# A change to a kernel

A Trainium2 kernel in raw Bass. Each change is traced through the code before it is run; then its result is given, and at the end why.

## The inputs

From the reference program:

~~~python
D_MODEL = 1024
BATCH = 1
SEQ = 512
DEPTH = 2
CHUNK = 64
N_MIXERS = 3
DEEPNORM_ALPHA = (2 * DEPTH) ** 0.25
DEEPNORM_BETA = (8 * DEPTH) ** -0.25
LN_EPS = 1e-5
RMS_EPS = 1e-6
NEG_INF = -1e30
GLA_HEADS = 4
GLA_DK = D_MODEL // 2 // GLA_HEADS
GLA_DV = D_MODEL // GLA_HEADS
GLA_GATE_RANK = 16
GLA_TAU = 16.0
GLA_HK = GLA_HEADS * GLA_DK
GLA_HV = GLA_HEADS * GLA_DV
RPA_HEADS = 16
RPA_HEAD_DIM = D_MODEL // RPA_HEADS
RPA_LEFT_CHUNKS = 8
RPA_BAND = (RPA_LEFT_CHUNKS + 1) * CHUNK
RPA_MAX_REL = 128
MLA_HEADS = 8
MLA_NOPE = 128
MLA_ROPE = 64
MLA_V = 128
MLA_Q_RANK = 384
MLA_KV_RANK = 256
MLA_QK = MLA_NOPE + MLA_ROPE
ROPE_BASE = 10000.0
Q_BLOCK = 128
FFN_HIDDEN = -(-8 * D_MODEL // (3 * 256)) * 256
N_GLA = len(range(0, DEPTH, N_MIXERS))
N_RPA = len(range(1, DEPTH, N_MIXERS))
N_MLA = len(range(2, DEPTH, N_MIXERS))
kernel_name = "hybrid_gla_chunkrel_mla_deepnorm"
_drawn_inputs = setup_inputs
def setup_inputs(seed: int = 0) -> dict:
    key = jax.random.key(seed)
    ks = jax.random.split(key, 20)
    D = D_MODEL
    gla_cols = 2 * GLA_HK + 2 * GLA_HV + GLA_GATE_RANK
    mla_cols = MLA_Q_RANK + MLA_KV_RANK + MLA_ROPE
    return {
        "x": jax.random.normal(ks[0], (BATCH, SEQ, D), jnp.float32),
        "gla_w_in": _w(ks[1], (N_GLA, D, gla_cols), D),
        "gla_w_gate_up": _w(ks[2], (N_GLA, GLA_GATE_RANK, GLA_HK), GLA_GATE_RANK),
        "gla_b_gate": 0.1 * jax.random.normal(ks[3], (N_GLA, GLA_HK), jnp.float32),
        "gla_norm_g": 1.0 + 0.02 * jax.random.normal(ks[4], (N_GLA, GLA_HV), jnp.float32),
        "gla_w_out": _w(ks[5], (N_GLA, GLA_HV, D), GLA_HV, DEEPNORM_BETA),
        "rpa_w_in": _w(ks[6], (N_RPA, D, 3 * D), D),
        "rpa_rel_bias": 0.5 * jax.random.normal(ks[7], (N_RPA, RPA_HEADS, 2 * RPA_MAX_REL + 1), jnp.float32),
        "rpa_w_out": _w(ks[8], (N_RPA, D, D), D, DEEPNORM_BETA),
        "mla_w_in": _w(ks[9], (N_MLA, D, mla_cols), D),
        "mla_q_norm_g": 1.0 + 0.02 * jax.random.normal(ks[10], (N_MLA, MLA_Q_RANK), jnp.float32),
        "mla_kv_norm_g": 1.0 + 0.02 * jax.random.normal(ks[11], (N_MLA, MLA_KV_RANK), jnp.float32),
        "mla_w_uq": _w(ks[12], (N_MLA, MLA_Q_RANK, MLA_HEADS * MLA_QK), MLA_Q_RANK),
        "mla_w_ukv": _w(ks[13], (N_MLA, MLA_KV_RANK, MLA_HEADS * (MLA_NOPE + MLA_V)), MLA_KV_RANK),
        "mla_w_out": _w(ks[14], (N_MLA, MLA_HEADS * MLA_V, D), MLA_HEADS * MLA_V, DEEPNORM_BETA),
        "ffn_w_in": _w(ks[15], (DEPTH, D, 2 * FFN_HIDDEN), D),
        "ffn_w_out": _w(ks[16], (DEPTH, FFN_HIDDEN, D), FFN_HIDDEN, DEEPNORM_BETA),
        "ln_g": 1.0 + 0.02 * jax.random.normal(ks[17], (DEPTH, 2, D), jnp.float32),
        "ln_b": 0.02 * jax.random.normal(ks[18], (DEPTH, 2, D), jnp.float32),
    }
def setup_inputs(seed=0):
    import zlib
    import numpy as np
    out = dict(_drawn_inputs(seed))
    spreads = {}
    factors = {'gla_b_gate': 6.384, 'gla_norm_g': 8.0, 'rpa_rel_bias': 2.886}
    for name, (base, spread) in spreads.items():
        noise = np.random.default_rng([zlib.crc32(name.encode()), seed]).standard_normal(out[name].shape)
        drawn = base * np.exp(spread * noise) if base else spread * noise
        out[name] = __import__('jax').numpy.asarray(drawn.astype(out[name].dtype))
    for name, factor in factors.items():
        out[name] = (out[name] * factor).astype(out[name].dtype)
    return out
~~~

## The kernel

This version passes the check below. Parts that the changes do not touch are left out, as marked.

~~~python
from contextlib import ExitStack
import numpy as np
import concourse.bass as bass
from concourse import mybir
F32 = mybir.dt.float32
F32R = mybir.dt.float32r
I32 = mybir.dt.int32
ALU = mybir.AluOpType
ACT = mybir.ActivationFunctionType
AX = mybir.AxisListType
P = 128
D_MODEL = 1024
SEQ = 512
DEPTH = 2
CHUNK = 64
ALPHA = (2 * DEPTH) ** 0.25
LN_EPS = 1e-5
ROOT_D = 1024 ** -0.5
NEG_INF = -1e30
KD = D_MODEL // P
TILES = SEQ // P
HALF = 512
CHUNKS = SEQ // CHUNK
GLA_HEADS = 4
GLA_DK = D_MODEL // 2 // GLA_HEADS
GLA_DV = D_MODEL // GLA_HEADS
# ... lines 27 to 32 left out
RPA_D = D_MODEL // RPA_HEADS
# ... lines 34 to 36 left out
FFN = -(-8 * D_MODEL // (3 * 256)) * 256
# ... lines 38 to 68 left out
def build_program(nc, a):
    ctx = ExitStack()
    with ctx:
# ... lines 72 to 74 left out
        def sb(name, shape, dt=F32):
            size = 4
            for s in shape[1:]:
                size *= s
            at = place[0]
            place[0] += (size + 31) // 32 * 32
            return sb_at(name, shape, dt, at)
        def sem(name):
            return ctx.enter_context(nc.semaphore(name))
        raw = sb("raw", [P, RAWS, 2, SLAB])
        w_hi = sb("w_hi", [P, RING, SLAB], F32R)
        w_lo = sb("w_lo", [P, RING, SLAB], F32R)
        t_hi = sb("t_hi", [P, KD, SEQ], F32R)
        t_lo = sb("t_lo", [P, KD, SEQ], F32R)
        h = sb("h", [P, TILES, D_MODEL])
        gb_at = place[0]
        ln_gb = sb("ln_gb", [P, 2, D_MODEL])
        region = place[0]
        a_hi = sb("a_hi", [P, KF, SEQ], F32R)
        a_lo = sb("a_lo", [P, KF, SEQ], F32R)
        region_end = place[0]
        gate_at = place[0]
        gate_s = sb("gate_s", [P, 2, SEQ])
        prod_at = place[0]
        prod = sb("prod", [P, 2, SEQ])
        prod_end = place[0]
        ident = sb("ident", [P, P])
        causal = sb("causal", [P, GLA_HEADS, P])
        minus_half = sb("minus_half", [P, GLA_HEADS])
        half_sum = sb("half_sum", [P, TILES, 2])
        neg_mean = sb("neg_mean", [P, TILES])
        mean = sb("mean", [P, TILES])
        variance = sb("variance", [P, TILES])
        var_eps = sb("var_eps", [P, TILES])
        rstd = sb("rstd", [P, TILES])
        bn_o = sb("bn_o", [P, TILES, GLA_HEADS, 6])
        mv_o = sb("mv_o", [P, TILES, GLA_HEADS, 2])
        var_eps_o = sb("var_eps_o", [P, TILES, GLA_HEADS])
        rstd_o = sb("rstd_o", [P, TILES, GLA_HEADS])
        shift_o = sb("shift_o", [P, TILES, GLA_HEADS])
        ends = sb("ends", [P, GLA_HEADS, TILES - 1])
        decay = sb("decay", [P, GLA_HEADS, TILES - 1])
        b_gate = sb("b_gate", [P, GLA_HEADS])
        far_bias = sb("far_bias", [P, RPA_HEADS])
        UNITS = RPA_HEADS * TILES
        PAIR_UNITS = 2 * TILES
# ... lines 121 to 126 stand in the diff
                size = 4
                for s in shape[1:]:
                    size *= s
                t = sb_at(name, shape, dt, at[0])
                at[0] += size
                assert at[0] <= end, name
                return t
            return get, at
        KB = 1024
        early_places = {FFN_IN[0]: [(24, 28), (32, 36), (8, 12), (16, 20)],
                        RPA_V: [(44 + 8 * j, 48 + 8 * j) for j in range(TAIL)],
                        FFN_IN[1]: [(32, 36), (40, 44), (76, 80), (68, 72)]}
        w_early = {b + j: [sb_at(f"early{i}_{j}_{part}", [P, SLAB], F32R, region + at * KB) for part, at in enumerate(places)]
                   for i, b in enumerate(EARLY) for j, places in enumerate(early_places[b])}
        def w_parts(n, cols):
            if n in w_early:
                return w_early[n][0][:, cols], w_early[n][1][:, cols]
            return w_hi[:, n % RING, cols], w_lo[:, n % RING, cols]
        get, at = carve(region, region_end)
        g_v = get("g_v", [P, TILES, D_MODEL])
# ... lines 147 to 150 left out
        g_rg = get("g_rg", [P, TILES, D_MODEL])
        on_at = at[0]
        g_on = get("g_on", [P, TILES, D_MODEL])
# ... lines 154 to 170 left out
        norm_g = sb_at("norm_g", [P, D_MODEL], F32, gate_at)
        keep = sb_at("keep", [P, SEQ], F32, prod_at)
        squared = sb_at("squared", [P, D_MODEL], F32, gate_at)
        centred = sb_at("centred", [P, D_MODEL], F32, prod_at)
# ... lines 175 to 187 left out
        bank = [ctx.enter_context(nc.psum_tensor(f"bank{i}", [P, HALF], F32)) for i in range(8)]
# ... lines 189 to 194 left out
        slab_done = sem("slab_done")
# ... lines 196 to 206 left out
        out_full = sem("out_full")
        acc_done = [sem(f"acc_done{n}") for n in range(4)]
        mean_done = [sem(f"mean_done{n}") for n in range(4)]
        squares = [sem(f"squares{n}") for n in range(4)]
        rstd_done = [sem(f"rstd_done{n}") for n in range(4)]
        normed = [sem(f"normed{n}") for n in range(4)]
# ... lines 213 to 264 left out
        k_lo_done = sem("k_lo_done")
        q_hi_done = sem("q_hi_done")
        q_lo_done = sem("q_lo_done")
        s_done = sem("s_done")
        exp_done = sem("exp_done")
        v_lo_done = sem("v_lo_done")
        inverted = sem("inverted")
        inv_spread = sem("inv_spread")
        inv_turned = sem("inv_turned")
        o_scaled = sem("o_scaled")
        p_turned = sem("p_turned")
        p_hi = sem("p_hi")
        p_lo = sem("p_lo")
        pv_done = sem("pv_done")
        o_half = sem("o_half")
        o_summed = sem("o_summed")
# ... lines 281 to 288 stand in the diff
        GLA_O_BANKS = [(2, 3), (0, 1), (2, 3), (0, 1)]
        GLA_U_BANKS = (6, 7)
        MIDDLE = P // 2 - 1
        KE_TOKENS = SEQ - P
        FIRST = [(True, 0, slice(0, HALF)), (False, 0, slice(0, SEQ)),
                 (True, 1, slice(HALF, SLAB)), (False, 1, slice(0, SEQ))]
        GATE_BANKS, UP_BANKS = [(6, 7), (0, 1)], [(2, 3), (2, 3)]
        V_HEADS = HALF // RPA_D
        RPA_V_BANKS = [4, 5, 0, 1, 2, 3, 6, 7]
        def own_half(hd):
            return slice(hd * RPA_D, (hd + 1) * RPA_D)
        def other_half(hd):
            return own_half(1 - hd)
        def unit(s):
            return s // PAIR_UNITS, s % PAIR_UNITS // 2, s % 2
        def weight_blocks(s):
            _, t, hd = unit(s)
            if hd == 0:
                return slice(t + 1, t + 1 + 5 * t + 1, 5)
            return slice(15 - 5 * t, 15 + t + 1, 6)
        def key_blocks(hd, j):
            return slice(6 * j + 1, 5 * j + 5) if hd == 0 else slice(15 - 5 * j, 19 - 6 * j)
        @block.sync
        def _(sp):
            def load_pair(pair, slot):
                sp.dma_start(raw[:, slot, :, :], a["stream"][pair]).then_inc(raw_full[slot], 16)
            for i, (of_slab, j, cols) in enumerate(FIRST):
                if of_slab:
                    sp.dma_start(raw[:, 0, 0, cols], a["stream"][0][:, 0, cols]).then_inc(first_full[i], 16)
            sp.dma_start(raw[:, 0, 1, :], a["stream"][0][:, 1, :]).then_inc(raw_full[0], 16)
            load_pair(1, 1)
            sp.dma_start(wg_raw[:, :, :], a["w_gate_down"]).then_inc(small_full, 16)
            sp.dma_start(w_up[:, :], a["w_gate_up"]).then_inc(small_full, 16)
            sp.dma_start(b_gate[:, :], a["b_gate"]).then_inc(small_full, 16)
            with sp.Fori(1, SLABS // (2 * RAWS)) as i:
                for slot in range(RAWS):
                    sp.wait_ge(hi_done, i * (2 * RAWS) + (2 * slot + 2 - 2 * RAWS))
                    sp.wait_ge(lo_done, i * (2 * RAWS) + (2 * slot + 2 - 2 * RAWS))
                    load_pair(i * RAWS + slot, slot)
            for t in range(TILES - 1):
                sp.wait_ge(normed[3], t + 1)
# ... lines 330 to 338 stand in the diff
                if n >= SLABS:
                    return
                pair = place_of(n) // 2
                more = 0 if i is None else i
                act.wait_ge(raw_full[pair % RAWS], more * 16 + 16 * (pair // RAWS + 1))
                before = n - 2 * RING if early_of(n - RING) is not None and first else n - RING
                if early_of(n) is not None:
                    if n < RPA_V:
                        act.wait_ge(inter_done, TILES - 1)
                    elif n < RPA_KQ:
                        act.wait_ge(slab_done, FFN_OUT[0] + 4 * early_of(n) + 4)
                    else:
                        if early_of(n) == 0:
                            act.wait_ge(s_done, UNITS - PAIR_UNITS)
                        elif early_of(n) == 1:
                            act.wait_ge(s_done, UNITS)
# ... lines 355 to 358 left out
                elif n >= RING:
                    act.wait_ge(slab_done, more * RING + (before + 1))
                nc.scalar.activation(w_parts(n, slice(0, SLAB))[0], raw[:, pair % RAWS, n % 2, :],
                                     ACT.Copy).then_inc(hi_done, 2 if n == 1 else 1)
            def turned_high(which, t, banks):
                for half in range(2):
                    act.wait_ge(turned[which], 2 * t + half + 1)
                    nc.scalar.activation(
                        t_hi[:, 4 * half:4 * half + 4, t * P:(t + 1) * P],
                        bank[banks[t][half]][:, :].rearrange("p (k c) -> p k c", k=4),
                        ACT.Copy).then_inc(turned_hi[which], 1)
            def load_gb(n):
                if n > 0:
                    act.wait_ge(normed[n - 1], TILES)
                act.dma_start(ln_gb[:, :, :], a["ln_gb"][n].partition_broadcast(P)).then_inc(gb_full, 16)
            def token_major(which, n0, bank_of, copy_out):
                for half in range(2):
                    for k in range(KD // 2):
                        n = n0 + half * (KD // 2) + k
                        split_hi(n + RING)
                    for t in range(TILES):
                        if t < TILES - 1:
                            act.wait_ge(tok_done[which], half * (TILES - 1) + t + 1)
                        else:
                            act.wait_ge(slab_done, n0 + (half + 1) * (KD // 2))
                        copy_out(half, t, bank[bank_of(half, t)]).then_inc(tok_out[which], 1)
            def out_projection(n0, slabs, ln):
                banks = LN_BANKS[ln]
                for k in range(slabs - TAIL):
                    if ln == 1 and k == slabs - 2 * TAIL:
                        for j in range(TAIL):
                            split_hi(n0 + slabs + j)
                    split_hi(n0 + k + RING)
                def square(t):
                    act.wait_ge(mean_done[ln], t + 1)
# ... lines 394 to 401 stand in the diff
                turned_high(ln, 0, banks)
                square(2)
                turned_high(ln, 1, banks)
                square(3)
                turned_high(ln, 2, banks)
                turned_high(ln, 3, banks)
            def feed_forward(f, n0):
                def body(i, first):
                    for c in range(2):
                        act.wait_ge(slab_done, i * RING + (n0 + 2 * c + 1))
                        if not first:
                            act.wait_ge(prod_done[f], i * 2 + (c - 1))
                        nc.scalar.activation(gate_s[:, c, :], bank[GATE_BANKS[f][c]][:, :], ACT.Silu).then_inc(silu_done[f], 1)
                        split_hi(n0 + 2 * c + RING, i, first)
                        split_hi(n0 + 2 * c + 1 + RING, i, first)
                        act.wait_ge(prod_done[f], i * 2 + (c + 1))
                        nc.scalar.activation(a_hi[:, bass.ds(i * 2 + c, 1), :], prod[:, bass.ds(c, 1), :],
# ... lines 419 to 422 left out
            for i, (of_slab, j, cols) in enumerate(FIRST):
                if not of_slab:
                    act.dma_start(x_t[:, j, cols], a["x_t"][:, j, cols]).then_inc(first_full[i], 16)
            for i in range(3):
                act.dma_start(x_t[:, 2 * i + 2:2 * i + 4, :], a["x_t"][:, 2 * i + 2:2 * i + 4, :]).then_inc(x_full[i], 16)
            for i, (of_slab, j, cols) in enumerate(FIRST):
                act.wait_ge(first_full[i], 16)
                if of_slab:
                    nc.scalar.activation(w_hi[:, 0, cols], raw[:, 0, 0, cols], ACT.Copy).then_inc(first_hi, 1)
                else:
                    nc.scalar.activation(t_hi[:, j, cols], x_t[:, j, cols], ACT.Copy).then_inc(first_hi, 1)
            act.wait_ge(first_hi, len(FIRST))
            for i in range(3):
                split_hi(i + 1)
                act.wait_ge(x_full[i], 16)
                chunks = slice(2 * i + 2, 2 * i + 4)
# ... lines 439 to 444 left out
            token_major(0, GLA_V, lambda half, t: 4 * half + t, lambda half, t, b: nc.scalar.activation(
                g_v[:, t, half * HALF:(half + 1) * HALF], b[:, :], ACT.Copy))
# ... lines 447 to 455 left out
            for hd in range(GLA_HEADS):
                act.wait_ge(up_done, hd + 1)
                nc.scalar.activation(g_e[:, hd, :], bank[hd][:, :], ACT.Abs, bias=b_gate[:, hd:hd + 1]).then_inc(abs_done, 1)
            act.wait_ge(abs_done, GLA_HEADS)
            nc.scalar.activation(g_e[:, :, :], g_e[:, :, :], ACT.Exp, scale=-1.0).then_inc(act_step, 1)
            act.wait_ge(act_step, 1)
            nc.scalar.activation(g_e[:, :, :], g_e[:, :, :], ACT.Ln, bias=1.0).then_inc(log_done, 1)
            split_hi(GLA_R + RING)
            act.wait_ge(centred_cum, 1)
            nc.scalar.activation(g_q[:, :, :], g_e[:, :, :], ACT.Exp, scale=1.0 / GLA_TAU).then_inc(exps_done, 1)
            split_hi(GLA_R + 1 + RING)
            nc.scalar.activation(g_ki[:, :, :], g_e[:, :, :], ACT.Exp, scale=-1.0 / GLA_TAU).then_inc(exps_done, 1)
            act.wait_ge(ends_done, 1)
            nc.scalar.activation(decay[:, :, :], ends[:, :, :], ACT.Exp, scale=1.0 / GLA_TAU).then_inc(exps_done, 1)
            act.wait_ge(rest_done, 1)
            nc.scalar.activation(g_ke[:, :, 0:KE_TOKENS], g_c[:, :, 0:KE_TOKENS], ACT.Exp, scale=1.0 / GLA_TAU).then_inc(exps_done, 1)
            for half in range(2):
# ... lines 473 to 476 left out
                for t in range(TILES):
                    if t < TILES - 1:
                        act.wait_ge(tok_done[1], half * (TILES - 1) + t + 1)
                    else:
                        act.wait_ge(slab_done, GLA_R + (half + 1) * (KD // 2))
                    nc.scalar.activation(g_rg[:, t, half * HALF:(half + 1) * HALF],
# ... lines 483 to 490 left out
            def normalise_o(t):
                act.wait_ge(shift_done, t + 1)
                for hd in range(GLA_HEADS):
# ... lines 494 to 497 left out
                    last = nc.scalar.activation(g_on[:, t, hd * GLA_DV:(hd + 1) * GLA_DV], o, ACT.Identity,
                                                bias=shift_o[:, t, hd:hd + 1], scale=rstd_o[:, t, hd:hd + 1])
                last.then_inc(o_out, 1)
            def copy_o(t):
# ... lines 502 to 505 left out
                for half in range(2):
                    nc.scalar.activation(g_on[:, t, half * HALF:(half + 1) * HALF], bank[GLA_O_BANKS[t][half]][:, :],
# ... lines 508 to 541 left out
            def k_high(p):
                act.wait_ge(slab_done, RPA_KQ + 2 * p + 1)
# ... lines 544 to 546 left out
            def q_high(p):
                act.wait_ge(slab_done, RPA_KQ + 2 * p + 2)
                if p >= 2:
                    act.wait_ge(s_done, PAIR_UNITS * (p - 1))
                nc.scalar.activation(r_qk[p % 2]["q_hi"][:, :], bank[1][:, :], ACT.Copy, scale=-(RPA_D ** -0.5)).then_inc(q_hi_done, 1)
            def head_half(hd):
# ... lines 553 to 555 left out
                own, other = own_half(hd % 2), other_half(hd % 2)
                nc.scalar.activation(r_half[own, :], bank[6 + hd % 2][other, :], ACT.Copy).then_inc(o_half, 1)
# ... lines 558 to 575 left out
            def pair_high(p):
                if p == 0:
                    act.wait_ge(slab_done, RPA_OUT)
                act.wait_ge(o_scaled, p + 1)
                nc.scalar.activation(t_hi[:, p, :], r_o[p][:, :], ACT.Copy).then_inc(o_hi, 1)
            def exponents(s):
# ... lines 582 to 585 left out
                nc.scalar.activation(r_p[:, s % 4, 0:(t + 1) * P], bank[2 + hd][:, 0:(t + 1) * P], ACT.Exp,
                                     bias=neg_max[:, s:s + 1], scale=-1.0, accum_out=row_sum[:, s:s + 1]).then_inc(exp_done, 1)
# ... lines 588 to 595 left out
            act.wait_ge(normed[1], TILES)
# ... lines 597 to 647 left out
        def _(pool):
            steps = [0]
            def own(ins):
                steps[0] += 1
                ins.then_inc(pool_step, 1)
                pool.wait_ge(pool_step, steps[0])
            def split_lo(n, i=None):
                if n >= SLABS:
                    return
                more = 0 if i is None else i
                place = place_of(n)
                hi, lo = w_parts(n, slice(0, SLAB))
                pool.wait_ge(hi_done, more * RING + (place + 1))
                nc.gpsimd.tensor_tensor(lo, raw[:, place // 2 % RAWS, n % 2, :], hi.bitcast(F32), ALU.subtract
                                        ).then_inc(lo_done, 2 if n == 1 else 1)
            def out_projection(n0, slabs, ln):
                for k in range(slabs - TAIL):
                    if k == slabs - 2 * TAIL and ln == 1:
                        for j in range(TAIL):
                            split_lo(n0 + slabs + j)
# ... lines 668 to 673 stand in the diff
                with pool.Fori(0, KF // 2) as i:
                    for c in range(RING):
                        split_lo(n0 + c + RING, i)
            nc.gpsimd.memset(ident[:, :], 0.0).then_inc(consts, 1)
            nc.gpsimd.memset(causal[:, :, :], 1.0).then_inc(consts, 1)
            nc.gpsimd.memset(minus_half[:, :], -0.5).then_inc(consts, 1)
            nc.gpsimd.memset(keep[:, :], 1.0).then_inc(consts, 1)
            pool.wait_ge(consts, 4)
            nc.gpsimd.affine_select(out=ident[:, :], in_=ident[:, :], compare_op=ALU.not_equal, fill=1.0, base=0,
                                    pattern=[[-1, P]], channel_multiplier=1).then_inc(consts, 1)
            nc.gpsimd.affine_select(out=causal[:, :, :], in_=causal[:, :, :], compare_op=ALU.is_ge, fill=0.0, base=0,
                                    pattern=[[0, GLA_HEADS], [1, P]], channel_multiplier=-1).then_inc(consts, 1)
            pool.wait_ge(consts, 6)
            nc.gpsimd.memset(keep[:, :].rearrange("p (t i) -> p t i", i=P)[:, :, 0:1], 0.0).then_inc(consts, 1)
            pool.wait_ge(lo_done, RING)
            for n in range(GLA_V, GLA_R):
                split_lo(n + RING)
            pool.wait_ge(norm_full, 16)
            for half in range(2):
                for k in range(KD // 2):
                    split_lo(GLA_R + half * (KD // 2) + k + RING)
                for t in range(TILES):
                    cols = slice(half * HALF, (half + 1) * HALF)
                    pool.wait_ge(tok_out[1], half * TILES + t + 1)
                    nc.gpsimd.tensor_tensor(g_rg[:, t, cols], g_rg[:, t, cols], norm_g[:, cols], ALU.mult).then_inc(rg_done, 1)
            for n in range(GLA_QK, GLA_OUT):
                split_lo(n + RING)
            for t in range(TILES):
                pool.wait_ge(o_stats, t + 1)
                own(nc.gpsimd.tensor_scalar(var_eps_o[:, t, :], mv_o[:, t, :, 1], LN_EPS, None, ALU.add))
                nc.gpsimd.tensor_tensor(rstd_o[:, t, :], var_eps_o[:, t, :], minus_half[:, :], ALU.pow).then_inc(o_rstd, 1)
# ... lines 705 to 711 left out
            def bias_relative(p):
                pool.wait_ge(bias_full[p % 2], 32 * (p // 2 + 1))
                for hd in range(2):
                    own(nc.gpsimd.tensor_scalar(r_b[:, p % 2, hd, 2 * P:], r_b[:, p % 2, hd, 2 * P:],
                                                far_bias[:, 2 * p + hd:2 * p + hd + 1], -1.0, ALU.subtract, ALU.mult))
                nc.gpsimd.memset(r_b[0:CHUNK, p % 2, :, 3 * P + CHUNK:], -NEG_INF).then_inc(bias_ready, 1)
            pool.wait_ge(slab_done, RPA_V)
# ... lines 719 to 729 left out
            for p in range(RPA_PAIRS - 1):
                pool.wait_ge(o_hi, p + 1)
                nc.gpsimd.tensor_tensor(t_lo[:, p, :], r_o[p][:, :], t_hi[:, p, :].bitcast(F32), ALU.subtract).then_inc(o_lo, 1)
# ... lines 733 to 743 left out
        def _(dve):
            steps = [0]
            def own(ins):
                steps[0] += 1
                ins.then_inc(dve_step, 1)
                dve.wait_ge(dve_step, steps[0])
            def turned_low(which, t, banks):
                for half in range(2):
                    dve.wait_ge(turned_hi[which], 2 * t + half + 1)
                    nc.vector.tensor_tensor(
                        t_lo[:, 4 * half:4 * half + 4, t * P:(t + 1) * P],
                        bank[banks[t][half]][:, :].rearrange("p (k c) -> p k c", k=4),
                        t_hi[:, 4 * half:4 * half + 4, t * P:(t + 1) * P].bitcast(F32),
                        ALU.subtract).then_inc(turned_lo[which], 1)
            def layer_norm(ln, n_end):
                banks = LN_BANKS[ln]
                def add_half(t, half):
                    if t == TILES - 1 and half == 1:
                        dve.wait_ge(slab_done, n_end)
                    else:
                        dve.wait_ge(acc_done[ln], t + 1)
                    cols = slice(half * HALF, (half + 1) * HALF)
                    own(nc.vector.scalar_tensor_tensor(out=h[:, t, cols], in0=h[:, t, cols], scalar=ALPHA,
                                                       in1=bank[banks[t][half]][:, :], op0=ALU.mult, op1=ALU.add,
                                                       accum_out=half_sum[:, t, half:half + 1]))
                def means(t):
                    nc.vector.tensor_scalar(neg_mean[:, t:t + 1], half_sum[:, t, 0:1], half_sum[:, t, 1:2], -ROOT_D / D_MODEL,
                                            ALU.add, ALU.mult).then_inc(mean_done[ln], 1)
                    own(nc.vector.tensor_scalar(mean[:, t:t + 1], half_sum[:, t, 0:1], half_sum[:, t, 1:2], 1.0 / D_MODEL,
                                                ALU.add, ALU.mult))
                def centre(t):
                    add_half(t, 0)
                    add_half(t, 1)
                    means(t)
                    if t == 0:
                        dve.wait_ge(gb_full, 16 * (ln + 1))
                    else:
                        dve.wait_ge(normed[ln], t)
                    own(nc.vector.scalar_tensor_tensor(out=centred[:, :], in0=h[:, t, :], scalar=mean[:, t:t + 1],
                                                       in1=ln_gb[:, 0, :], op0=ALU.subtract, op1=ALU.mult))
                def scale(t, parts=1):
                    dve.wait_ge(rstd_done[ln], t + 1)
                    for part in range(parts):
                        cols = slice(part * D_MODEL // parts, (part + 1) * D_MODEL // parts)
                        nc.vector.scalar_tensor_tensor(out=h[:, t, cols], in0=centred[:, cols], scalar=rstd[:, t:t + 1],
                                                       in1=ln_gb[:, 1, cols], op0=ALU.mult, op1=ALU.add).then_inc(normed[ln], 1)
                if ln == 0:
                    dve.wait_ge(h_full, 16)
                if ln < 3:
                    centre(0)
                    scale(0)
                    centre(1)
                    scale(1)
                    turned_low(ln, 0, banks)
                    centre(2)
                    turned_low(ln, 1, banks)
                    scale(2)
                    centre(3)
                    scale(3)
# ... lines 803 to 811 stand in the diff
                        dve.wait_ge(slab_done, i * RING + (n0 + 2 * c + 2))
                        dve.wait_ge(silu_done[f], i * 2 + (c + 1))
                        nc.vector.tensor_tensor(prod[:, c, :], gate_s[:, c, :], bank[UP_BANKS[f][c]][:, :], ALU.mult).then_inc(prod_done[f], 1)
                        dve.wait_ge(a_hi_done[f], i * 2 + (c + 1))
                        nc.vector.tensor_tensor(a_lo[:, bass.ds(i * 2 + c, 1), :], prod[:, bass.ds(c, 1), :],
                                                a_hi[:, bass.ds(i * 2 + c, 1), :].bitcast(F32), ALU.subtract).then_inc(a_lo_done[f], 1)
                body(0)
                with dve.Fori(1, KF // 2) as i:
                    body(i)
            nc.vector.memset(g_am[:, :, :], 0.0).then_inc(am_zeroed, 1)
            for i, (of_slab, j, cols) in enumerate(FIRST):
                dve.wait_ge(first_hi, i + 1)
                if of_slab:
                    nc.vector.tensor_tensor(w_lo[:, 0, cols], raw[:, 0, 0, cols], w_hi[:, 0, cols].bitcast(F32),
                                            ALU.subtract).then_inc(first_lo, 1)
                else:
                    nc.vector.tensor_tensor(t_lo[:, j, cols], x_t[:, j, cols], t_hi[:, j, cols].bitcast(F32),
                                            ALU.subtract).then_inc(first_lo, 1)
            for i in range(3):
                n = i + 1
                dve.wait_ge(hi_done, n + 1)
                nc.vector.tensor_tensor(w_lo[:, n, :], raw[:, n // 2, n % 2, :], w_hi[:, n, :].bitcast(F32),
                                        ALU.subtract).then_inc(lo_done, 2 if n == 1 else 1)
                dve.wait_ge(x_hi, i + 1)
                chunks = slice(2 * i + 2, 2 * i + 4)
                nc.vector.tensor_tensor(t_lo[:, chunks, :], x_t[:, chunks, :], t_hi[:, chunks, :].bitcast(F32),
                                        ALU.subtract).then_inc(x_lo, 1)
# ... lines 839 to 843 left out
            nc.vector.tensor_tensor(wg[:, :, LOW:LOW + GLA_RANK], wg_raw[:, :, :], wg[:, :, 0:GLA_RANK].bitcast(F32),
                                    ALU.subtract).then_inc(wg_lo_done, 1)
            dve.wait_ge(up_hi_done, 2)
            for group in (1, 3):
                nc.vector.tensor_tensor(up_rows[group * LOW:group * LOW + GLA_RANK, :], w_up[:, :],
                                        up_rows[0:GLA_RANK, :].bitcast(F32), ALU.subtract).then_inc(up_lo_done, 1)
            dve.wait_ge(low_part, 1)
            nc.vector.tensor_tensor(g_part[0:GLA_RANK, :], bank[0][LOW:LOW + GLA_RANK, :], g_part[LOW:LOW + GLA_RANK, :],
                                    ALU.add).then_inc(low_sum, 1)
            dve.wait_ge(low_sum, 1)
            dve.wait_ge(low_hi_done, 2)
            for group in (2, 3):
                nc.vector.tensor_tensor(low_rows[group * LOW:group * LOW + GLA_RANK, :], g_part[0:GLA_RANK, :],
                                        low_rows[0:GLA_RANK, :].bitcast(F32), ALU.subtract).then_inc(low_lo_done, 1)
            for hd in range(GLA_HEADS):
# ... lines 859 to 862 left out
                nc.vector.tensor_scalar(g_c[:, hd, :], bank[hd][:, :], b_gate[:, hd:hd + 1], 0.0, ALU.add, ALU.min).then_inc(min_done, 1)
            dve.wait_ge(min_done, GLA_HEADS)
            dve.wait_ge(log_done, 1)
            own(nc.vector.tensor_tensor(g_c[:, :, :], g_c[:, :, :], g_e[:, :, :], ALU.subtract))
            dve.wait_ge(consts, 7)
            for hd in range(GLA_HEADS):
                nc.vector.tensor_tensor_scan(g_c[:, hd, :], keep[:, :], g_c[:, hd, :], 0.0, ALU.mult, ALU.add).then_inc(cum_done, 1)
            dve.wait_ge(cum_done, GLA_HEADS)
            cum = g_c[:, :, :].rearrange("p h (t i) -> p (h t) i", i=P)
            nc.vector.tensor_tensor(g_e[:, :, :].rearrange("p h (t i) -> p (h t) i", i=P), cum,
                                    cum[:, :, MIDDLE:MIDDLE + 1].to_broadcast([P, GLA_HEADS * TILES, P]),
                                    ALU.subtract).then_inc(centred_cum, 1)
            dve.wait_ge(centred_cum, 1)
            nc.vector.tensor_tensor(ends[:, :, :], g_e[:, :, :].rearrange("p h (t i) -> p h t i", i=P)[:, :, 0:TILES - 1, P - 1],
                                    g_c[:, :, :].rearrange("p h (t i) -> p h t i", i=P)[:, :, 1:TILES, MIDDLE],
                                    ALU.add).then_inc(ends_done, 1)
            dve.wait_ge(ends_done, 1)
            for hd in range(GLA_HEADS):
                last = nc.vector.tensor_tensor(g_c[:, hd, 0:KE_TOKENS].rearrange("p (t i) -> p t i", i=P),
                                               ends[:, hd, :].unsqueeze(2).to_broadcast([P, TILES - 1, P]),
                                               g_e[:, hd, 0:KE_TOKENS].rearrange("p (t i) -> p t i", i=P), ALU.subtract)
            last.then_inc(rest_done, 1)
            dve.wait_ge(exps_done, 4)
            for hd in range(GLA_HEADS):
                b_q, b_k = bank[4 + 2 * (hd % 2)], bank[5 + 2 * (hd % 2)]
                dve.wait_ge(slab_done, GLA_QK + 2 * hd + 1)
                nc.vector.scalar_tensor_tensor(out=g_q[:, hd, :], in0=b_q[:, :], scalar=GLA_DK ** -0.5, in1=g_q[:, hd, :],
                                               op0=ALU.mult, op1=ALU.mult).then_inc(qk_scaled, 1)
                dve.wait_ge(slab_done, GLA_QK + 2 * hd + 2)
                nc.vector.tensor_tensor(g_ke[:, hd, 0:KE_TOKENS], b_k[:, 0:KE_TOKENS], g_ke[:, hd, 0:KE_TOKENS],
                                        ALU.mult).then_inc(qk_scaled, 1)
                nc.vector.tensor_tensor(g_ki[:, hd, :], b_k[:, :], g_ki[:, hd, :], ALU.mult).then_inc(qk_scaled, 1)
# ... lines 895 to 900 left out
            def update_state(t):
# ... lines 902 to 906 left out
                for hd in range(GLA_HEADS):
# ... lines 908 to 911 left out
                    else:
                        last = nc.vector.scalar_tensor_tensor(out=new, in0=g_state[:, t % 2, hd, :], scalar=decay[:, hd, t:t + 1],
                                                              in1=upd, op0=ALU.mult, op1=ALU.add)
# ... lines 915 to 917 left out
            def gate_o(t):
# ... lines 919 to 921 left out
                nc.vector.tensor_tensor(g_on[:, t, :], g_on[:, t, :], g_rg[:, t, :], ALU.mult).then_inc(y_done, 1)
            def stats_o(t):
# ... lines 924 to 933 left out
                own(last)
# ... lines 935 to 937 left out
            def shift_of(t):
                dve.wait_ge(o_stats, t + 1)
                dve.wait_ge(o_rstd, t + 1)
                nc.vector.scalar_tensor_tensor(out=shift_o[:, t, :], in0=mv_o[:, t, :, 0], scalar=-1.0,
                                               in1=rstd_o[:, t, :], op0=ALU.mult, op1=ALU.mult).then_inc(shift_done, 1)
# ... lines 943 to 968 left out
            def k_low(p):
                dve.wait_ge(k_hi_done, p + 1)
                nc.vector.tensor_tensor(r_qk[p % 2]["k_lo"][:, :], bank[0][:, :], r_qk[p % 2]["k_hi"][:, :].bitcast(F32),
                                        ALU.subtract).then_inc(k_lo_done, 1)
            def q_low(p):
                dve.wait_ge(q_hi_done, p + 1)
                nc.vector.scalar_tensor_tensor(out=r_qk[p % 2]["q_lo"][:, :], in0=bank[1][:, :], scalar=-(RPA_D ** -0.5),
                                               in1=r_qk[p % 2]["q_hi"][:, :].bitcast(F32),
                                               op0=ALU.mult, op1=ALU.subtract).then_inc(q_lo_done, 1)
            def bias_and_max(s):
# ... lines 979 to 984 left out
                nc.vector.tensor_tensor_reduce(out=blk, in0=blk, in1=r_b[:, p % 2, hd, SEQ - keys:], scale=1.0, scalar=-NEG_INF,
                                               op0=ALU.add, op1=ALU.min, accum_out=neg_max[:, s:s + 1]).then_inc(s_biased, 1)
            def invert_sums(p):
                units = slice(p * PAIR_UNITS, (p + 1) * PAIR_UNITS)
                dve.wait_ge(exp_done, (p + 1) * PAIR_UNITS)
                nc.vector.reciprocal(inv_sum[:, units], row_sum[:, units]).then_inc(inverted, 1)
            def weights_low(s):
                _, t, hd = unit(s)
                dve.wait_ge(p_hi, s + 1)
                nc.vector.tensor_tensor(pt_lo[:, weight_blocks(s), :],
                                        bank[4 + hd][:, 0:(t + 1) * P].rearrange("p (j c) -> p j c", c=P),
                                        pt_hi[:, weight_blocks(s), :].bitcast(F32), ALU.subtract).then_inc(p_lo, 1)
            def head_sum(hd):
                rows = own_half(hd % 2)
                dve.wait_ge(o_half, hd + 1)
                nc.vector.tensor_tensor(r_o[hd // 2][rows, :], bank[6 + hd % 2][rows, :], r_half[rows, :],
                                        ALU.add).then_inc(o_summed, 1)
            def scale_heads(p):
                dve.wait_ge(o_summed, 2 * p + 2)
                dve.wait_ge(inv_turned, p + 1)
                nc.vector.tensor_tensor(r_o[p][:, :], r_o[p][:, :], bank[6][:, :], ALU.mult).then_inc(o_scaled, 1)
            def last_pair_low():
                dve.wait_ge(o_hi, RPA_PAIRS)
                nc.vector.tensor_tensor(t_lo[:, RPA_PAIRS - 1, :], r_o[RPA_PAIRS - 1][:, :],
                                        t_hi[:, RPA_PAIRS - 1, :].bitcast(F32), ALU.subtract).then_inc(last_lo, 1)
            for half in range(2):
                for t in range(TILES):
                    heads = slice(V_HEADS * half, V_HEADS * (half + 1))
                    dve.wait_ge(tok_out[2], half * TILES + t + 1)
                    nc.vector.tensor_tensor(r_v[:, t, heads, 1, :],
                                            bank[RPA_V_BANKS[4 * half + t]][:, :].rearrange("p (h d) -> p h d", d=RPA_D),
                                            r_v[:, t, heads, 0, :].bitcast(F32), ALU.subtract).then_inc(v_lo_done, 1)
# ... lines 1017 to 1048 left out
        def _(pe):
# ... lines 1050 to 1053 left out
            def columns_piece(n, b, ks, toks=slice(0, SEQ)):
                for k in ks:
                    last = three(bank[b][:, toks], *w_parts(n, slice(k * P, (k + 1) * P)), t_hi[:, k, toks], t_lo[:, k, toks],
                                 k == 0, k == KD - 1)
                return last
            def token_major(which, n0, bank_of, free=None, behind_ln=None, beside=None):
                def part(half, kk, t, js=range(2)):
                    n = n0 + half * (KD // 2) + kk
                    for j in js:
                        k = 2 * kk + j
                        toks = slice(t * P, (t + 1) * P)
                        cols = slice(j * HALF, (j + 1) * HALF)
                        last = three(bank[bank_of(half, t)][:, :], t_hi[:, k, toks], t_lo[:, k, toks],
                                     *w_parts(n, cols), k == 0, k == KD - 1)
# ... lines 1068 to 1070 left out
                for half in range(2):
                    groups = [(0, 1), (2, 3)] if half == 0 and behind_ln is not None else [(0, 1, 2, 3)]
                    for g, tiles in enumerate(groups):
                        for kk in range(KD // 2):
                            n = n0 + half * (KD // 2) + kk
                            if which == 0 and n == n0:
# ... lines 1077 to 1081 left out
                                last.then_inc(slab_done, 1)
                                continue
# ... lines 1084 to 1093 left out
                            if g == len(groups) - 1:
                                last.then_inc(slab_done, 1)
# ... lines 1096 to 1099 left out
            def turn(which, t, src, banks):
                for half in range(2):
                    for k in range(4):
                        last = nc.tensor.transpose(bank[banks[t][half]][:, k * P:(k + 1) * P],
                                                   src[:, t, (4 * half + k) * P:(4 * half + k + 1) * P], ident[:, :])
                    last.then_inc(turned[which], 1)
            def turn_normed(ln, t):
                pe.wait_ge(normed[ln], t + 1)
                turn(ln, t, h, LN_BANKS[ln])
            def out_part(n0, slabs, l_hi, l_lo, ln, k, t, halves=range(2)):
                toks = slice(t * P, (t + 1) * P)
                for half in halves:
                    cols = slice(half * HALF, (half + 1) * HALF)
                    last = three(bank[LN_BANKS[ln][t][half]][:, :], l_hi[:, k, toks], l_lo[:, k, toks],
                                 *w_parts(n0 + k, cols), k == 0, k == slabs - 1)
                return last
            def out_projection(n0, slabs, l_hi, l_lo, ln, ready, free, first=None, beside=None, early=False):
# ... lines 1117 to 1119 left out
                for g, tiles in enumerate(groups):
                    for k in range(slabs - TAIL):
# ... lines 1122 to 1124 left out
                        for t in tiles:
                            if early and t == 0:
                                continue
# ... lines 1128 to 1130 left out
                        if g == len(groups) - 1:
                            last.then_inc(slab_done, 1)
                        else:
                            beside(g, k)
                for t in range(TILES):
                    halves = [(0,), (1,)] if t == TILES - 1 else [(0, 1)]
                    for cols in halves:
                        for k in range(slabs - TAIL, slabs):
# ... lines 1139 to 1141 left out
                            last = out_part(n0, slabs, l_hi, l_lo, ln, k, t, cols)
                            if t == TILES - 1 and 1 in cols:
                                last.then_inc(slab_done, 1)
                            if k == slabs - t - 1 and t >= 2 and ln < 3 and 0 in cols:
                                turn_normed(ln, t - 2)
                        if t < TILES - 1 or cols == (0,):
                            last.then_inc(acc_done[ln], 1)
            def feed_forward(f, n0, ln):
                def bank_of(c):
                    return (UP_BANKS if c % 2 else GATE_BANKS)[f][c // 2]
                for g in range(2):
                    pe.wait_ge(turned_lo[ln], 4 * g + 4)
                    for c in range(RING):
                        if g == 0:
                            pe.wait_ge(lo_done, place_of(n0 + c) + 1)
                        last = columns_piece(n0 + c, bank_of(c), range(KD), slice(g * 2 * P, (g + 1) * 2 * P))
                        if g == 1:
                            last.then_inc(slab_done, 1)
                        elif c in (1, 2):
                            turn_normed(ln, c + 1)
                with pe.Fori(1, KF // 2) as i:
                    for c in range(RING):
                        pe.wait_ge(lo_done, i * RING + (n0 + c + 1))
                        pe.wait_ge((prod_done if c % 2 else silu_done)[f], i * 2 + (c // 2 - 1))
                        columns_piece(n0 + RING + c, bank_of(c), range(KD)).then_inc(slab_done, 1)
# ... lines 1167 to 1190 left out
            for hd in range(GLA_HEADS):
                for is_k in range(2):
# ... lines 1193 to 1198 left out
                    columns_piece(n, 4 + 2 * (hd % 2) + is_k, range(KD)).then_inc(slab_done, 1)
# ... lines 1200 to 1204 left out
            def gla_scores(t, heads=range(GLA_HEADS)):
                toks = slice(t * P, (t + 1) * P)
# ... lines 1207 to 1291 left out
            def kq_piece(n, is_q, k, p):
# ... lines 1293 to 1299 left out
                if k == KD - 1:
                    last.then_inc(slab_done, 1)
            def scores(s):
                p, t, _ = unit(s)
                toks = slice(t * P, (t + 1) * P)
                keys = slice(0, (t + 1) * P)
# ... lines 1306 to 1412 left out
def _token_major(w):
    return w.reshape(KD // 2, 2, P, 2, HALF).transpose(3, 0, 2, 1, 4).reshape(KD, P, SLAB)
def _paired(x, y):
    return np.stack([x, y], axis=1).reshape(-1, P, SLAB)
def kernel(x, gla_w_in, gla_w_gate_up, gla_b_gate, gla_norm_g, gla_w_out,
# ... lines 1418 to 1430 left out
    stream = np.concatenate(
# ... lines 1432 to 1434 left out
        + [_token_major(r_in[:, 2 * D_MODEL:]),
           _paired(_columns(r_in[:, D_MODEL:2 * D_MODEL]), _columns(r_in[:, :D_MODEL])), _rows(np.asarray(rpa_w_out)[0])]
# ... lines 1437 to 1441 left out
    arrays = {
# ... lines 1443 to 1451 left out
        "ln_gb": np.ascontiguousarray(np.stack([np.asarray(ln_g), np.asarray(ln_b)], axis=2).reshape(2 * DEPTH, 2, D_MODEL)),
# ... lines 1453 to 1456 left out
    aps["out"] = nc.dram_tensor("out", (SEQ, D_MODEL), F32, kind="ExternalOutput").ap()
    build_program(nc, aps)
    r = run_bass_kernel_spmd(nc, [arrays], core_ids=[0])
    return r.results[0]["out"].reshape(1, SEQ, D_MODEL)
~~~

## The check

Each version is built for the chip and then run in the instruction-level simulator with its race detector on. The run must end, and the outputs must be finite and agree with the reference within bounds. A version can fail by a data race, a semaphore race, a deadlock, NaN or inf, wrong values, a read of memory that it has not written, or a refusal by the build. The simulator fills memory that was never written with NaN and refuses most reads of bytes that still belong to an earlier tile. The race detector takes semaphore waits and drains, with what follows from them, as order. Queue order serves between TensorE's matmuls and transposes, except in the row-tile case below; on another engine it does not order a compute instruction's write after an earlier compute instruction's read, whatever the distance. It also counts as data races, when nothing orders them, two engines on one PSUM bank and 32-partition quadrant, reads included; two matmuls from different row tiles of one tiling mode into one bank and quadrant; and two Pool instructions in which different Q7 cores both read or both write the same 16 partitions, the cores being counted from each operand's start partition. A wait on an engine's compute instruction covers its earlier compute instructions. Most reads of SBUF or PSUM bytes last written under another tensor's name are refused, padding included.

## Change 1, to the kernel above

~~~diff
--- before.py
+++ after.py
@@ -121,6 +121,9 @@
         neg_max = sb("neg_max", [P, UNITS])
         row_sum = sb("row_sum", [P, UNITS])
         inv_sum = sb("inv_sum", [P, UNITS])
+        neg_shift = sb("neg_shift", [P, 1])
+        shift_off = sb("shift_off", [P, 1])
+        last_var = sb("last_var", [P, 3])
         def carve(start, end):
             at = [start]
             def get(name, shape, dt=F32):
@@ -281,8 +284,11 @@
         o_hi = sem("o_hi")
         o_lo = sem("o_lo")
         last_lo = sem("last_lo")
+        shift_known = sem("shift_known")
+        last_added = sem("last_added")
         block = ctx.enter_context(nc.Block())
         GLA_YT = 3
+        LATE = slice(D_MODEL - HALF // 2, D_MODEL)
         LN_BANKS = [[(6, 7), (2, 3), (4, 5), (0, 1)], [(4, 5), (0, 1), (2, 3), (6, 7)],
                     [(0, 1), (2, 3), (4, 5), (6, 7)], [(4, 5), (6, 7), (0, 1), (2, 3)]]
         GLA_Y_BANKS = [(4, 5), (2, 3), (4, 5), (0, 1)]
@@ -330,9 +336,9 @@
                 sp.dma_start(a["out"][t * P:(t + 1) * P, :], h[:, t, :]).then_inc(out_full, 16)
             for half in range(2):
                 sp.wait_ge(normed[3], TILES + half)
-                cols = slice(half * HALF, (half + 1) * HALF)
+                cols = slice(half * HALF, (half + 1) * HALF - half * HALF // 2)
                 sp.dma_start(a["out"][(TILES - 1) * P:, cols], h[:, TILES - 1, cols]).then_inc(out_full, 16)
-            sp.wait_ge(out_full, 16 * (TILES + 1))
+            sp.wait_ge(out_full, 16 * (TILES + 2))
         @block.scalar
         def _(act):
             def split_hi(n, i=None, first=True):
@@ -394,8 +400,19 @@
                     nc.scalar.activation(squared[:, :], h[:, t, :], ACT.Square, bias=neg_mean[:, t:t + 1], scale=ROOT_D,
                                          accum_out=variance[:, t:t + 1]).then_inc(squares[ln], 1)
                 if ln == 3:
-                    for t in range(TILES):
+                    for t in range(TILES - 1):
                         square(t)
+                    act.wait_ge(squares[ln], TILES - 1)
+                    act.wait_ge(shift_known, 1)
+                    for half in range(2):
+                        if half == 1:
+                            act.wait_ge(last_added, 1)
+                        nc.scalar.activation(squared[:, half * HALF:(half + 1) * HALF],
+                                             h[:, TILES - 1, half * HALF:(half + 1) * HALF], ACT.Square,
+                                             bias=neg_shift[:, 0:1], scale=ROOT_D,
+                                             accum_out=last_var[:, half:half + 1]).then_inc(squares[ln], 1)
+                    act.wait_ge(normed[3], TILES + 1)
+                    act.dma_start(a["out"][(TILES - 1) * P:, LATE], h[:, TILES - 1, LATE]).then_inc(out_full, 16)
                     return
                 square(0)
                 square(1)
@@ -668,6 +685,17 @@
                     split_lo(n0 + k + RING)
                 for t in range(TILES):
                     pool.wait_ge(squares[ln], t + 1)
+                    if ln == 3 and t == TILES - 1:
+                        pool.wait_ge(last_added, 1)
+                        own(nc.gpsimd.tensor_scalar(shift_off[:, :], half_sum[:, t, 1:2], half_sum[:, t, 0:1], 1.0 / D_MODEL,
+                                                    ALU.subtract, ALU.mult))
+                        own(nc.gpsimd.tensor_tensor(shift_off[:, :], shift_off[:, :], shift_off[:, :], ALU.mult))
+                        own(nc.gpsimd.tensor_scalar(last_var[:, 2:3], last_var[:, 0:1], LN_EPS, shift_off[:, 0:1],
+                                                    ALU.add, ALU.subtract))
+                        pool.wait_ge(squares[ln], TILES + 1)
+                        own(nc.gpsimd.tensor_tensor(var_eps[:, t:t + 1], last_var[:, 1:2], last_var[:, 2:3], ALU.add))
+                        nc.gpsimd.tensor_tensor(rstd[:, t:t + 1], var_eps[:, t:t + 1], minus_half[:, 0:1], ALU.pow).then_inc(rstd_done[ln], 1)
+                        continue
                     own(nc.gpsimd.tensor_scalar(var_eps[:, t:t + 1], variance[:, t:t + 1], LN_EPS, None, ALU.add))
                     nc.gpsimd.tensor_tensor(rstd[:, t:t + 1], var_eps[:, t:t + 1], minus_half[:, 0:1], ALU.pow).then_inc(rstd_done[ln], 1)
             def feed_forward(n0):
@@ -803,9 +831,26 @@
                     turned_low(ln, 2, banks)
                     turned_low(ln, 3, banks)
                     return
-                for t in range(TILES):
-                    centre(t)
-                    scale(t, 2 if t == TILES - 1 else 1)
+                centre(0)
+                scale(0)
+                centre(1)
+                scale(1)
+                centre(2)
+                t = TILES - 1
+                add_half(t, 0)
+                nc.vector.tensor_scalar(neg_shift[:, :], half_sum[:, t, 0:1], -ROOT_D / HALF, None, ALU.mult).then_inc(shift_known, 1)
+                scale(2)
+                dve.wait_ge(slab_done, n_end)
+                nc.vector.scalar_tensor_tensor(out=h[:, t, HALF:], in0=h[:, t, HALF:], scalar=ALPHA,
+                                               in1=bank[banks[t][1]][:, :], op0=ALU.mult, op1=ALU.add,
+                                               accum_out=half_sum[:, t, 1:2]).then_inc(last_added, 1)
+                dve.wait_ge(last_added, 1)
+                own(nc.vector.tensor_scalar(mean[:, t:t + 1], half_sum[:, t, 0:1], half_sum[:, t, 1:2], 1.0 / D_MODEL,
+                                            ALU.add, ALU.mult))
+                dve.wait_ge(normed[ln], t)
+                own(nc.vector.scalar_tensor_tensor(out=centred[:, :], in0=h[:, t, :], scalar=mean[:, t:t + 1],
+                                                   in1=ln_gb[:, 0, :], op0=ALU.subtract, op1=ALU.mult))
+                scale(t, 2)
             def feed_forward(f, n0):
                 def body(i):
                     for c in range(2):
~~~

### Trace

1. Hunks in order.
 - SBUF gains `neg_shift` [P,1], `shift_off` [P,1] and `last_var` [P,3].
 - Semaphores `shift_known` and `last_added` are added, with the slice `LATE` = 768:1024.
 - Sync: the second half of the last output tile is cut to 512:768, and the final wait on `out_full` becomes 16*(TILES+2).
 - Scalar, ln 3: tiles 0 to 2 keep `square`; tile 3 takes two half squares into `last_var`, then a DMA of `LATE`.
 - Pool, t = 3 of ln 3: variance comes from `half_sum` and `last_var`.
 - Vector, ln 3: the loop is unrolled, and tile 3's first half is added before `scale(2)`.

2. Space. `RAWS` is 2 by the prologue's slots 0 and 1, `RING` is 4 by the four prologue slabs, `SLAB` is 1024 and KF is 2816/128 = 22. The large tensors are raw 16384, w 32768, t 32768, h 16384, ln_gb 8192, a 90112, gate_s 4096 and prod 4096, which total 204800 bytes. The small ones, from `ident` to `inv_sum`, add 512+2048+224+384+128+192+128+32+64+768 = 4480. The three new ones take 96, since each is padded to 32. The total is 209376 against about 212992 (208 KiB, the usable size in the Trainium skill's SBUF page), which leaves about 3.6 KB. The starting offset is in left-out lines.

3. Is the formula right? S0 and S1 are the half sums. `neg_shift` = -ROOT_D*S0/512, so each Square sums (h - S0/512)^2/1024. The variance is the sum of both halves less (mean - S0/512)^2. mean - S0/512 = (S0+S1)/1024 - S0/512 = (S1-S0)/1024. Pool computes `half_sum[:, t, 1:2]` minus `half_sum[:, t, 0:1]`, times 1/D_MODEL, then squares it. `last_var[:, 2:3]` = last_var0 + LN_EPS - off^2, and `var_eps` adds last_var1. The algebra holds, and the first half's mean is a mild shift, so cancellation is small.

4. Can Vector stall? `centre(2)` issues `mean_done[3]` = 3 before `add_half(3, 0)`, which waits for `acc_done[3]` >= 4. PE gives acc_done once each for t = 0, 1, 2 and once for t = 3 with cols (0,), so 4 is reached, and the printed PE loop waits on nothing from `normed[3]`. Scalar's `square(2)` and Pool's third rstd need only mean_done 3. `scale(2)` then gets rstd_done 3. No cycle arises.

5. First half of tile 3. `add_half` ends in `own`, so h[:,3,0:512] and half_sum[:,3,0] are complete before `neg_shift` is written with `shift_known`. The PSUM read is bank 2 while PE may write bank 3 (`LN_BANKS[3][3]` = (2, 3)): different banks.

6. Scalar. `squares[ln]` >= 3 closes the overwrite of `squared` after square(2). `shift_known` >= 1 covers h's first half and `neg_shift`. Half 0 writes squared 0:512 and last_var column 0, raising squares to 4. Half 1 waits for `last_added`, writes squared 512:1024 and column 1, and raises squares to 5. Could Vector's write of h[:,3,512:] meet Scalar's read of half 0? The columns are disjoint.

7. Does anything wait for the dropped fourth `mean_done[3]`? Only `square` waits on it, and `square(3)` is no longer called for ln 3. The new path uses neither neg_mean[:,3] nor variance[:,3].

8. Pool at t = 3. squares >= 4 covers column 0; `last_added` >= 1 covers half_sum column 1, and column 0 as an earlier Vector instruction. Each intermediate is wrapped in `own`, so the chain shift_off, its square, last_var column 2 and var_eps is ordered. squares >= 5 precedes the read of column 1. While Pool writes column 2, Scalar may write column 1: different bytes. All operands are SBUF, fp32, [P,1] and start at partition 0, so each Q7 core stays on its own 16 partitions. Pointer scalars on Pool's tensor_scalar appear in `bias_relative` too; here the second call puts the immediate first and the pointer second, and both are per-partition scalar operands of fp32. The final pow raises rstd_done[3] to 4, after the loop's 1, 2 and 3, and `continue` skips the ordinary path.

9. Vector's tail. After `slab_done` n_end, the second add reads bank 3, which PE has finished, and writes h[:,3,512:] with `last_added`; the wait on last_added 1 follows. `mean` reads both half sums and `own` completes it. Does the write of `centred` race with scale(2)'s read of it? `dve.wait_ge(normed[ln], t)` with t = 3 waits for exactly scale(2), whose increment is the third. Earlier, centre(1) and centre(2) wait for normed 1 and 2. `gb_full` was met in centre(0).

10. `scale(3, 2)` waits for rstd_done 4. It overwrites h[:,3,:], which Scalar read for both squares; Pool's wait on squares >= 5 precedes rstd, so those reads are finished. The `centred` instruction that read h is waited through `own`. normed[3] goes 3, 4, 5.

11. Output. Sync at normed >= 4 stores columns 0:512, which the first part has written; part two writes 512:1024 meanwhile, disjoint. At normed >= 5 Sync stores 512:768 and Scalar, after `normed[3]` >= TILES + 1 = 5, stores 768:1024. The destinations are disjoint and cover all of 0:1024.

12. Could `out_full` be a semaphore race with two issuing engines? The transfers are three tiles, two pieces from Sync and one from Scalar: six, 96 in all. The only printed wait is for 16*(4+2) = 96, the full total, so no subset can meet it. The Trainium skill's DMA page warns that partial counts on a shared semaphore prove nothing about one transfer; a wait for the whole total avoids that.

13. First reads of the new tensors: `neg_shift` is written by Vector before Scalar reads it; `shift_off` by Pool before Pool; last_var columns 0 and 1 by Scalar and column 2 by Pool, each ahead of the wait that guards its read. No bytes come from another name.

14. Weighing. No fault was found. The riskiest new access is the reuse of `centred` and the rewriting of h[:,3,:] around the delayed `scale(2)`; it is closed by `dve.wait_ge(normed[ln], t)` and by Pool's `pool.wait_ge(squares[ln], TILES + 1)`. The remaining doubt lies in how the builder takes the immediate-then-pointer scalars. The forecast is a pass.

Verdict before the run: it passes the check (chance of passing: 91 in 100).

### Result

The version passed the check. It also gave the right result on a Trainium2 chip.

## Why change 1 passed

A near version failed with a data race:

~~~text
RaceCondition: Single-core race (core 0)
WRITE(s_squared_128) without proper synchronization with prior op WRITE(s_squared_128) which is Activation instruction #607, but this WRITE is only synchronized with Activation instructions through #606.
Prior Instruction I-1416 : ACT Activation wait:S[mean_done3]>=3 out=[dt.float32@s_squared_128_set:[[1024, 128], [1, 1024]], dt.float32@s_variance_66_set+2:[[4, 128], [1, 1]]] in=[dt.float32@s_h_54_set+2048:[[4096, 128], [1, 1024]], dt.float32@s_neg_mean_64_set+2:[[4, 128], [1, 1]], 0.03125, 0] func=ActivationFunctionType.Square  update:S[squares3]++1
[cut]
~~~

From that version to this one:

~~~diff
--- before.py
+++ after.py
@@ -403,4 +403,5 @@
                     for t in range(TILES - 1):
                         square(t)
+                    act.wait_ge(squares[ln], TILES - 1)
                     act.wait_ge(shift_known, 1)
                     for half in range(2):
~~~

The likeliest break was the reuse of `squared` on Scalar. `square(2)` writes all of `squared`; the new half squares of tile 3 overwrite it. By the check's rule, queue order off TensorE does not order a write after an earlier read, and the message shows the same for a write after an earlier write, so a semaphore path is needed.

In the kernel before the change that path was indirect: `square(3)` waited for `mean_done[3]` of 4, which Vector gave only after `scale(2)`, itself behind `rstd_done[3]` of 3, which Pool gave after `squares[3]` of 3. The change adds tile 3's first half, and issues `shift_known`, before `scale(2)`. So `shift_known` says nothing about `square(2)`.

`act.wait_ge(squares[ln], TILES - 1)` supplies the missing order: it waits for 3, the count that `square(2)` raises.

The near version lacked only that line. Its message names `s_squared_128` written twice; the prior write is I-1416, a Square that waits for `mean_done3` of 3 and updates `squares3`, which is `square(2)`. The later write was synchronised only through Activation #606, not #607. The cut message does not print the later instruction; it is likely the first half square.

The tail is closed too: Pool waits for `squares` of 5 before the last rstd, so Vector rewrites tile 3's `h` after both reads.

The trace in hindsight. The forecast was right. Step 6 decided it: it names `squares[ln]` >= 3 as closing the overwrite of `squared`. It does not say why `shift_known` alone fails, which is that `neg_shift` now comes before `scale(2)`.

Step 14 is false in "The riskiest new access is the reuse of `centred`": the wait `dve.wait_ge(normed[ln], t)` already stood in `centre`, and the near version broke at `squared`. Step 8 is false in "both are per-partition scalar operands of fp32": `LN_EPS` is an immediate, one constant for all partitions, and only `shift_off[:, 0:1]` is read per partition; the verdict does not rest on it.

The recounted totals agree: 204800, 4480, 209376, and 96 for `out_full`. The pass settles the doubt over Pool's immediate-then-pointer scalars and the space doubt from the unseen starting offset.

To carry over. When work is moved earlier on one engine and a new semaphore replaces the old one, check which scratch overwrites the old semaphore ordered only indirectly, here `squared` through `scale(2)`, and find the wait that now covers them.
